# A change to a kernel

A Trainium2 kernel in raw Bass. Each change is traced through the code before it is run; then its result is given, and at the end why.

## The inputs

From the reference program:

~~~python
D_MODEL = 1024
BATCH = 1
SEQ = 512
DEPTH = 2
DEC_BATCH = 8
DEC_SEQ = 4
PAST_LEN = 1024
PAGE_SIZE = 128
HA_HEADS = 4
HA_DK = 128
HA_DV = 128
HB_HEADS = 8
HB_DIM = 64
HC_HEADS = 4
HC_DK = 128
HC_DV = 128
CONV_W = 4
PEER_HEADS = 8
PEER_TOPK = 16
N_KEYS = 128
N_EXPERTS = N_KEYS * N_KEYS
PEER_QDIM = 256
LIN_CHUNK = 64
Q_BLOCK = 128
PEER_BLOCK = 128
EPS = 1e-6
A_W = HA_HEADS * HA_DK
A_V = HA_HEADS * HA_DV
B_W = HB_HEADS * HB_DIM
C_K = HC_HEADS * HC_DK
C_V = HC_HEADS * HC_DV
CONV_CH = 2 * C_K + C_V
IN_WIDTH = 2 * A_W + 2 * A_V + 3 * B_W + HB_HEADS + 2 * C_K + 2 * C_V + 2 * HC_HEADS + 3 * D_MODEL
kernel_name = "hybrid_hgrn2_fox_gdn_peer_adaln_step"
~~~

The reference program's inputs, by name, type and shape:

~~~text
x_prompt: float32 [1, 512, 1024]
x_sample: float32 [8, 4, 1024]
c_prompt: float32 [1, 1024]
c_sample: float32 [8, 1024]
cache_fox_k: float32 [2, 80, 128, 8, 64]
cache_fox_v: float32 [2, 80, 128, 8, 64]
cache_fox_logf: float32 [2, 80, 128, 8]
page_table: int32 [8, 8]
state_hgrn: float32 [2, 8, 4, 128, 128]
state_gdn: float32 [2, 8, 4, 128, 128]
state_gdn_conv: float32 [2, 8, 3, 1536]
w_ada: float32 [2, 1024, 6144]
b_ada: float32 [2, 6144]
norm_mix: float32 [2, 1024]
norm_ffn: float32 [2, 1024]
w_in: float32 [2, 1024, 8720]
hgrn_lb_logits: float32 [2, 512]
hgrn_norm: float32 [2, 128]
fox_b_f: float32 [2, 8]
fox_q_norm: float32 [2, 64]
fox_k_norm: float32 [2, 64]
gdn_conv_w: float32 [2, 4, 1536]
gdn_a_log: float32 [2, 4]
gdn_dt_bias: float32 [2, 4]
gdn_norm: float32 [2, 128]
w_br_a: float32 [2, 512, 1024]
w_br_b: float32 [2, 512, 1024]
w_br_c: float32 [2, 512, 1024]
w_out: float32 [2, 1024, 1024]
peer_w_q: float32 [2, 1024, 2048]
peer_keys: float32 [2, 2, 128, 128]
peer_u: float32 [2, 16384, 1024]
peer_v: float32 [2, 16384, 1024]
~~~

## The kernel

This version passes the check below. Parts that the changes do not touch are left out, as marked.

~~~python
import numpy as np
import concourse.bass as bass
from concourse import mybir
ALU = mybir.AluOpType
ACT = mybir.ActivationFunctionType
F32 = mybir.dt.float32
U32 = mybir.dt.uint32
I32 = mybir.dt.int32
AX = mybir.AxisListType
P = 128
DM = 1024
DC = DM // P
L = 2
TP, NSEQ, TS = 512, 8, 4
TSA = NSEQ * TS
T = TP + TSA
HT = T // 2
NT = TP // P
H = 4
HB = 8
PAST, PAGE = 1024, 128
NPG = PAST // PAGE
EPS = 1e-6
NK = 128
KT = 16
JS = 2
NEG = -1e30
LOWEST = -3.0e38
S_F, S_K, S_Q, S_GA, S_ZC, S_I, S_QC, S_KC, S_VC, S_QB, S_KB, S_VB = (4 * i for i in range(12))
S_MG, S_QP, S_XSQ, S_SC, S_CD = 12, 12, 28, 36, 40
NSLOT = 48
RING = 4
G_ADA, G_Z, G_GT, G_BR, G_OUT, G_Q = 12, 11, 6, 4, 2, 4
B_Z = G_ADA
B_GT = B_Z + G_Z
B_BR = B_GT + G_GT
B_OUT = B_BR + G_BR
B_Q = B_OUT + G_OUT
G_W = B_Q + G_Q
G_U, G_V = 32, 32
G_ALL = G_W + 2 * G_U + G_V
NGT = 24
GM_SEQ, GM_CONV, GM_GDN = 40, 160, 46
def gate_at(p, k):
    return GM_SEQ + GM_CONV + GM_GDN * p + GM_GDN * k // 18
def gate_tile(n):
    return (B_GT * RING) + n // 3 * 5 + (0, 2, 3)[n % 3]
def branch_tile(n):
    return (B_GT * RING) + n // 2 * 5 + (1, 4)[n % 2]
CN = {}
# ... lines 51 to 56 left out
NCN = _o
PR = {}
# ... lines 59 to 63 left out
NPR = _o
C_CN = NSLOT * T
C_W = C_CN + NCN
NTILE = 13
C_SQ = C_W + NTILE * 512
TD = 2 * P
TG = T - TD
C_OH = NK * TD
C_ROW = C_OH + 4 * 512
C_DOT = C_ROW + 2 * DM
NAR = 37408
BLOCKS = (0, 4, 1, 2, 3)
PCOL = (TD, TD + P, 0, P, 2 * TD)
GCOL = {0: 0, 1: P, 4: 2 * P, 2: 288, 3: 288 + P}
C_SC = {0: 18432, 4: 20480, 1: 20992, 2: 23040, 3: 25088}
C_CD = 27136
C_TK = 29184
NROW = 2 * P + TSA
assert C_SQ + 4 * T <= NAR and C_DOT + TG <= NAR
def gathered(n):
    return (0, n) if n < P else (1, n - P) if n < 2 * P else (4, n - 2 * P)
def shape_constants():
# ... lines 86 to 88 left out
    def put(name, a):
        o, w = CN[name]
        a = np.asarray(a, np.float32).reshape(a.shape[0], -1)
        assert a.shape[1] == w, name
        c[:a.shape[0], o:o + w] = a
# ... lines 94 to 123 left out
def build(nc, a, o):
    sb = lambda name, shape, dt=F32: nc.alloc_sbuf_tensor(name, shape, dt)
    AR = sb("arena", [P, NAR])
    xT = sb("xT", [P, DC, T])
    hflat = sb("hT", [P, DC * T])
    hT = hflat[:, :].rearrange("p (c t) -> p c t", c=DC)
    hD = hflat[:, 0:DC * TD].rearrange("p (c t) -> p c t", c=DC)
    hG = hflat[:, DC * TD:DC * T].rearrange("p (c t) -> p c t", c=DC)
    ring = sb("ring", [P, RING, DC, P])
    ident = sb("ident", [P, P])
    ones = sb("ones", [P, P])
    iota = sb("iota", [P, P])
    MOD = sb("MOD", [P, 48, 9])
    PRM = sb("PRM", [P, NPR])
    cT = sb("cT", [P, DC, 9])
    LB = sb("LB", [P, L, H])
    LBC = sb("LBC", [P, 2, H])
    RO = sb("RO", [P, 3, T])
    epsc = sb("epsc", [P, 3])
    pcol = sb("pcol", [P, 3])
    rs8 = sb("rs8", [P, 2, HB])
    PS = nc.alloc_psum_tensor("PS", [P, 8, 512], F32)
    def slots(i, n):
        return AR[:, i * T:(i + n) * T].rearrange("p (s t) -> p s t", t=T)
    ZALL = slots(0, NSLOT)
    W = [AR[:, C_W + 512 * i:C_W + 512 * (i + 1)] for i in range(NTILE)]
    wide = lambda i, n: AR[:, C_W + 512 * i:C_W + 512 * i + n]
    SQ = [AR[:, C_SQ + T * i:C_SQ + T * (i + 1)] for i in range(4)]
    cn = lambda n: AR[:, C_CN + CN[n][0]:C_CN + CN[n][0] + CN[n][1]]
# ... lines 153 to 155 left out
    KBETA, QE = Is, GAs
    RRt = slots(0, 8)
    R_L, R_B, R_G, R_F, R_E, R_D, R_X, R_Y = (RRt[0:16, i, :] for i in range(8))
    ZS = RO[0:16, 0, :]
    XSQ = slots(S_XSQ, 8)
    MT = AR[0:9, 0:6 * DM]
    MG = slots(S_MG, 8)
    QP = slots(S_QP, 16)
    halves = lambda ap: ap.rearrange("p (a b) -> p a b", a=2)
    pair = lambda b: PS[:, b:b + 2, 0:HT]
    WB = AR[:, 0:NK * TD].rearrange("p (i t) -> p i t", t=TD)
    WBt = AR[:, 0:NK * TD].rearrange("p (i t) -> p t i", t=TD)
    ROf = RO[:, :, :].rearrange("p j t -> p (j t)")
    ROd = ROf[:, 0:3 * TD].rearrange("p (j t) -> p j t", j=3)
    GW = ROf[:, 3 * TD:3 * TD + 544]
    IDX = ROf[:, 3 * TD + 544:3 * TD + 544 + TG].bitcast(U32)
    DOT = AR[:, C_DOT:C_DOT + TG]
    ROW = [AR[:, C_ROW:C_ROW + DM], AR[:, C_ROW + DM:C_ROW + 2 * DM],
           hflat[:, DC * TD:DC * TD + DM], hflat[:, DC * TD + DM:DC * TD + 2 * DM]]
    SG = [AR[:, C_ROW + 4 * TG * i:C_ROW + 4 * TG * (i + 1)].rearrange("p (i t) -> p i t", t=TG) for i in range(2)]
    GB = [AR[:, C_OH + TD * i:C_OH + TD * (i + 1)] for i in range(8)]
    EIX = {0: hflat[:, DC * T - 2 * P:DC * T - P], 1: hflat[:, DC * T - P:DC * T], 4: AR[:, C_DOT + TG:C_DOT + TG + TSA]}
    vrows = nc.dram_tensor("v_rows", [NK * NK, DM], F32, kind="Internal").ap()
    vlaid = vrows.rearrange("(g r j) (d n) -> g d j r n", r=8, j=NK, n=P)
    gate_rows = nc.dram_tensor("gate_tiles", [NGT, P, T], F32, kind="Internal").ap()
    GST = [SQ[2][:, 0:HT], SQ[2][:, HT:T]]
    GIN = [ZALL[:, 20 + b, :] for b in range(6)]
    gelus = nc.dram_tensor("gelu_rows", [NK * NK * TG, 1], F32, kind="Internal").ap()
    gstore = gelus.rearrange("(k i j t) o -> k j i (t o)", i=4, j=NK, t=TG)
    HTK = {0: PS[:, 0:2, :], 1: PS[:, 4:6, :], 4: PS[:, 6:8, :]}
    htk = lambda blk: HTK[blk].rearrange("p a b -> p (a b)")
    YT = {0: AR[:, C_OH:C_OH + DM], 1: AR[:, C_OH + DM:C_OH + 2 * DM], 4: AR[:, C_OH:C_OH + DM]}
    DIJ = {2: AR[:, C_TK + 1792:C_TK + 1792 + 2 * P], 3: AR[:, C_TK + 2048:C_TK + 2048 + 2 * P]}
    OHJ = [AR[:, C_OH + 512 * i:C_OH + 512 * (i + 1)].rearrange("p (t j) -> p t j", t=4) for i in range(2)]
    OHI = [AR[:, C_OH + 1024 + 512 * i:C_OH + 1024 + 512 * (i + 1)].rearrange("p (t j) -> p t j", t=4) for i in range(2)]
    EGL = RO[:, 2, 400:448].rearrange("p (h n) -> p h n", h=H)
    CT = RO[:, 1, 0:400].rearrange("p (n k r) -> p n k r", n=5, k=5)
    nmx = sb("nmx", [P, 3])
    RC = sb("RC", [P, 4])
    rtmp = sb("rtmp", [P, TSA])
    CO = RO[:, 2, 0:324].rearrange("p (n t) -> p n t", n=12)
    iota16 = iota[:, 0:16]
    NTS = [(i * P, P) for i in range(NT)] + [(TP, TSA)]
    init_ld, init_v, init_c = (nc.alloc_semaphore(n) for n in ("init_loads", "init_bounds", "init_silu"))
    class Sig:
        def __init__(self, name, n, first=0):
            self.sem, self.n, self.first, self.name = nc.alloc_semaphore(name), n, first, name
        def at(self, l, k):
            return l * self.n + (k + self.first)
    sem = nc.alloc_semaphore
# ... lines 206 to 221 left out
    HN = ([(S_Q + h, "sel1", h, 1, "hg") for h in range(4)],
# ... lines 223 to 225 left out
    HN_BASE, HN_ROWS = (0, 4, 12), (4, 8, 20)
    HN_SCALE = (1.0 / P, 1.0, 1.0 / P)
# ... lines 228 to 250 left out
    gi_ld = [Sig(f"gate_loaded{b}", 16 * NGT // 6) for b in range(6)]
    mg_mm, mg_sg, mg_v = Sig("merge_branch_a_mm", 8), Sig("merge_gate", 24), Sig("merged", 24, 4)
    wo_v = Sig("out_added", 8, 2)
    qj_s = Sig("query_ready", 16, 2)
    sc_mm, sc_s, sc_us = Sig("key_scores_mm", 5), Sig("key_scores_ready", 5), Sig("key_scores_used", 5)
    tk_v, sx_e, rt_v = Sig("best_centred", 1), Sig("best_exp", 1), Sig("routes_ready", 1)
    ex_r = Sig("expert_picks_known", 1)
    vn_ld = Sig("v_rows_laid", 16 * NK)
    sg_s = Sig("gelu_rows_staged", 32)
    ag_st = [Sig(f"gelu_rows_stored{b}", 16 * 16) for b in range(2)]
    el_ld = [Sig(f"picked_gelu_loaded{c}", 16 * TSA) for c in range(NROW // TSA)]
    a_v = Sig("expert_act_ready", NK, 8)
    rr_mm, rr_s = Sig("routes_t_mm", 2), Sig("routes_t_ready", 2)
    oi_v, oh_mm, w_ev = Sig("onehots_ready", 64), Sig("weights_mm", 64), Sig("weights_ready", 64, 2)
    gl_s = Sig("expert_gelu", 256, 2)
    yd_v = Sig("dense_out_added", 8, 2)
    row_ld = [Sig(f"expert_row_loaded{b}", 16 * NROW // 4) for b in range(4)]
    row_us = Sig("expert_row_used", NROW)
    ya_v, ya_s, yt_mm = Sig("gathered_out_ready", 3), Sig("gathered_out_copied", 3), Sig("gathered_out_t_mm", 3)
    y_v = Sig("layer_done", 1, 1)
    PTAB = RO[0:1, 2, 448:512].bitcast(I32)
    LG = AR[:, 6 * T:6 * T + 1056]
    k_pages = lambda q: AR[:, 12 * T + (q % 2) * 4096:12 * T + (q % 2 + 1) * 4096].rearrange("p (c s) -> p c s", c=4)
    probs1 = lambda q: AR[:, 12 * T + 8192 + (q % 2) * 1056:12 * T + 8192 + (q % 2 + 1) * 1056]
    def v_page(q, pg):
        o_ = C_W + (8 + pg) * 512 if q % 2 == 0 else pg * 512 if pg < 6 else C_W + (5 + pg - 6) * 512
        return AR[:, o_:o_ + 512]
    def tiles_in(l, k):
        return (l * G_ALL + k + 1) * 16
    def tiles_used(l, k):
        return l * G_ALL + k + 1
# ... lines 282 to 284 left out
    def _(sp):
        with sp.Fori(0, L) as l:
# ... lines 287 to 290 left out
            for n in range(G_Z * RING):
# ... lines 292 to 294 left out
                for m in range(3 * n, min(3 * n + 3, NK)):
                    g8, d = m // DC, m % DC
                    sp.dma_start(vlaid[g8, d], a["uv"][l * 256 + (NK + d * 16 + g8)]).then_inc(vn_ld.sem, 16)
            def gate_store(n, hf):
                sp.wait_ge(gt_s.sem, gt_s.at(l, 2 * n + hf + 1))
                sp.nop(nofuse=True)
                sp.dma_start(gate_rows[n][:, hf * HT:(hf + 1) * HT], GST[hf]).then_inc(gt_st[hf].sem, 16)
            def branch_load(n):
                sp.wait_ge(ring_used[n % 4], l * G_ALL + B_BR + n // 4)
                sp.dma_start(ring[:, n % 4, :, :], a["wst"][l * (G_W * RING) + branch_tile(n)]).then_inc(ring_full[n % 4], 16)
# ... lines 305 to 330 left out
            def gate_load(n):
                if n >= 6:
                    sp.wait_ge(mg_v.sem, mg_v.at(l, n - 5))
                    sp.nop(nofuse=True)
                sp.dma_start(GIN[n % 6], gate_rows[n]).then_inc(gi_ld[n % 6].sem, 16)
# ... lines 336 to 355 left out
    def _(g):
        for dst, src in ((xT[:, :, :], a["x"]), (ident[:, :], a["id"]), (ones[:, :], a["ones"]), (iota[:, :], a["iota"]),
                         (cT[:, :, :], a["c"]), (LB[:, :, :], a["lb"])):
# ... lines 359 to 374 left out
        with g.Fori(0, L) as l:
# ... lines 376 to 417 left out
                if q >= 2:
                    g.wait_ge(qo_mm.sem, qo_mm.at(l, q - 1))
                    g.nop(nofuse=True)
                for pg in range(NPG):
                    r = g.value_load(PTAB[0:1, q * NPG + pg:q * NPG + pg + 1], min_val=0, max_val=a["ck"].shape[1] - 1)
                    g.dma_start(v_page(q, pg), a["cvv"][l, r]).then_inc(vc_ld[q % 2].sem, 16)
            with g.Fori(0, 16) as k:
                for b in range(2):
                    g.wait_ge(sg_s.sem, sg_s.at(l, k * 2 + (b + 1)))
                    g.dma_start(gstore[k * 2 + b], SG[b]).then_inc(ag_st[b].sem, 16)
            for b in range(2):
                g.wait_ge(ag_st[b].sem, ag_st[b].at(l, 16 * 16))
                g.nop(nofuse=True)
            g.wait_ge(ex_r.sem, ex_r.at(l, 1))
            g.nop(nofuse=True)
            def picked_gelu(n):
                blk, k = gathered(n)
                g.indirect_dma_start(DOT[:, GCOL[blk] + k:GCOL[blk] + k + 1], None, gelus,
                                     bass.IndirectOffsetOnAxis(ap=EIX[blk][:, k:k + 1].bitcast(U32), axis=0)).then_inc(el_ld[n // TSA].sem, 16)
            for n in range(2 * TSA):
                picked_gelu(n)
            g.wait_ge(vn_ld.sem, vn_ld.at(l, 16 * NK))
            g.nop(nofuse=True)
            for n in range(NROW):
                if n + 2 * TSA < NROW:
                    picked_gelu(n + 2 * TSA)
                blk, k = gathered(n)
                if n >= 4:
                    g.wait_ge(row_us.sem, row_us.at(l, n - 3))
                    g.nop(nofuse=True)
                g.indirect_dma_start(ROW[n % 4], None, vrows,
                                     bass.IndirectOffsetOnAxis(ap=IDX[:, GCOL[blk] + k:GCOL[blk] + k + 1], axis=0)).then_inc(row_ld[n % 4].sem, 16)
        g.wait_ge(y_v.sem, y_v.at(L - 1, 1))
        g.nop(nofuse=True)
        g.dma_start(o["x"], xT[:, :, :]).then_inc(out_st.sem, 16)
        g.wait_ge(out_st.sem, L * 16 * 6 + 16)
        g.wait_ge(ss_st.sem, L * ss_st.n)
    @block.tensor
    def _(pe):
        mm = nc.tensor.matmul
        tr = nc.tensor.transpose
        def spread(row):
            return ident[0:16, row:row + 1].to_broadcast([16, P])
        def chunk_mm(dst, w, src):
            for hf in range(2):
                for c in range(DC):
                    i = mm(dst[:, hf, :], w[:, c, :], src[:, c, hf * HT:(hf + 1) * HT], start=(c == 0), stop=(c == DC - 1))
            return i
        def norm_mm(l, n, src):
            pe.wait_ge(sq_r.sem, sq_r.at(l, n + 1))
            pe.nop(nofuse=True)
            for hf in range(2):
                for c in range(DC):
                    i = mm(PS[:, 4 + hf, 0:HT], ones[:, :], src[:, c, hf * HT:(hf + 1) * HT], start=(c == 0), stop=(c == DC - 1))
            i.then_inc(ms_mm.sem, 1)
# ... lines 473 to 496 left out
        with pe.Fori(0, L) as l:
# ... lines 498 to 541 left out
            def z_tile(k, s):
                pe.wait_ge(ring_full[s], tiles_in(l, k + B_Z))
                pe.wait_ge(z_ev.sem, z_ev.at(l, k * 4 + (s - 1)))
                chunk_mm(pair(2 * (s % 2)), ring[:, s, :, :], hT).then_inc(ring_used[s], 1)
# ... lines 546 to 643 left out
                def four(bank, lhs, rhs):
                    for h in range(H):
                        ho = slice(h * w, (h + 1) * w)
                        i = mm(PS[0:w, bank, ho], lhs[0:w, ho], rhs[0:w, ho], start=True, stop=True)
                    return i
# ... lines 649 to 799 left out
            def fox_scores(j):
                i, h = j // HB, j % HB
                hp, N = slice(64 * (h % 2), 64 * (h % 2) + 64), (i + 1) * P
                if j >= 3:
                    pe.wait_ge(fs_ex.sem, fs_ex.at(l, j - 2))
                    pe.nop(nofuse=True)
                b = (0, 1, 7)[j % 3]
                mm(PS[:, b, 0:N], QBs[hp, h // 2, i * P:(i + 1) * P], KBs[hp, h // 2, 0:N], start=True, stop=False)
                mm(PS[:, b, i * P:N], ident[:, :], cn("neg"), start=False, stop=False, skip_group_check=True)
                mm(PS[:, b, 0:N], cn("nsel")[0:16, h:h + 1].to_broadcast([16, P]), R_F[:, 0:N], start=False, stop=True).then_inc(fs_mm.sem, 1)
            def fox_probs_t(j):
                pe.wait_ge(fs_ex.sem, fs_ex.at(l, j + 1))
                pe.nop(nofuse=True)
                if j >= 2:
                    pe.wait_ge(fp_cp.sem, fp_cp.at(l, j - 1))
                    pe.nop(nofuse=True)
                for k in range(j // HB + 1):
                    t_ = tr(PS[:, 2 + j % 2, k * P:(k + 1) * P], W[5 + j % 2][:, k * P:(k + 1) * P], ident[:, :])
                t_.then_inc(fp_mm.sem, 1)
            def fox_out(j):
                i, h = j // HB, j % HB
                pe.wait_ge(fp_cp.sem, fp_cp.at(l, j + 1))
                pe.nop(nofuse=True)
                if h == 0 and i >= 2:
                    pe.wait_ge(fn_r.sem, fn_r.at(l, i - 1))
                    pe.nop(nofuse=True)
                for k in range(i + 1):
                    t_ = mm(PS[:, 4 + i % 2, h * 64:(h + 1) * 64], W[7 + j % 2][:, k * P:(k + 1) * P], W[k][:, h * 64:(h + 1) * 64],
                            start=(k == 0), stop=(k == i))
                t_.then_inc(fo_mm.sem, 1)
            def fox_out_t(i):
                pe.wait_ge(fn_r.sem, fn_r.at(l, i + 1))
                pe.nop(nofuse=True)
                if i:
                    pe.wait_ge(ft_cp.sem, ft_cp.at(l, i))
                    pe.nop(nofuse=True)
                for c in range(4):
                    t_ = tr(PS[:, 6, c * P:(c + 1) * P], W[10][:, c * P:(c + 1) * P], ident[:, :])
                t_.then_inc(ft_mm.sem, 1)
# ... lines 839 to 854 left out
            QBD = wide(2, 1024).rearrange("p (q c m) -> p q c m", q=NSEQ, c=4)
# ... lines 856 to 870 left out
            def seq_out(q):
                pe.wait_ge(qn_r.sem, qn_r.at(l, q + 1))
                pe.nop(nofuse=True)
                if q:
                    pe.wait_ge(qt_cp.sem, qt_cp.at(l, q))
                    pe.nop(nofuse=True)
                for c in range(4):
                    i = mm(PS[:, 5, c * TS:(c + 1) * TS], W[0][0:32, c * P:(c + 1) * P], cn("selt")[0:32, :], start=True, stop=True)
                i.then_inc(qt_mm.sem, 1)
            seq_scores(0)
            for q in range(NSEQ):
                pe.wait_ge(qs_ex.sem, qs_ex.at(l, q + 1))
                pe.nop(nofuse=True)
                for k in range(8):
                    tr(PS[:, 3, k * 32:(k + 1) * 32], probs1(q)[0:32, k * P:(k + 1) * P], ident[0:32, 0:32])
                tr(PS[0:32, 3, 256:288], probs1(q)[0:32, PAST:PAST + 32], ident[0:32, 0:32]).then_inc(qp_mm.sem, 1)
                if q + 1 < NSEQ:
                    seq_scores(q + 1)
# ... lines 889 to 952 left out
            def expert_dots(src, n, k, s, first):
                pe.wait_ge(ring_full[s], tiles_in(l, k + (G_W + first)))
                pe.wait_ge(gl_s.sem, gl_s.at(l, k * 4 + (first * 4 + s - 1)))
                for c in range(DC):
                    i = mm(PS[:, 2 + s % 2, 0:n], ring[:, s, c, :], src[:, c, :], start=(c == 0), stop=(c == DC - 1))
                i.then_inc(ring_used[s], 1)
# ... lines 959 to 967 left out
            with pe.Fori(0, 16) as k:
                for s in range(RING):
# ... lines 970 to 973 left out
                    for j in range(4):
                        i = mm(PS[:, 6 + b, j * P:(j + 1) * P], OHJ[b][:, j, :], OHI[b][:, j, :], start=True, stop=True)
                    i.then_inc(oh_mm.sem, 1)
            with pe.Fori(0, G_U) as k:
                for s in range(RING):
                    expert_dots(hD, TD, k, s, G_U)
            pe.wait_ge(a_v.sem, a_v.at(l, NK))
            pe.nop(nofuse=True)
            def out_chunk(d, b):
                pe.wait_ge(yd_v.sem, yd_v.at(l, d * 2 + (b - 1)))
                for k in range(4):
                    for s in range(RING):
                        pe.wait_ge(ring_full[s], tiles_in(l, (d * 2 + b) * 4 + k + (G_W + 2 * G_U)))
                        for j in range(8):
                            row = (k * 4 + s) * 8 + j
                            i = mm(PS[:, 2 + b, 0:TD], ring[:, s, j, :], WB[:, row, :], start=(row == 0), stop=(row == NK - 1))
                        i.then_inc(ring_used[s], 1)
            def turned(n, blk):
                pe.wait_ge(ya_s.sem, ya_s.at(l, n + 1))
                pe.nop(nofuse=True)
                for c in range(DC):
                    src = YT[blk][:, c * P:(c + 1) * P]
                    if blk < NT:
                        i = tr(HTK[blk][:, c // 4, (c % 4) * P:(c % 4 + 1) * P], src, ident[:, :])
                    else:
                        for q in range(4):
                            i = mm(HTK[4][:, 0, c * TSA:(c + 1) * TSA], src, ident[:, q * TSA:(q + 1) * TSA], start=(q == 0), stop=(q == 3))
                i.then_inc(yt_mm.sem, 1)
            with pe.Fori(0, 3) as d:
                for b in range(2):
                    out_chunk(d, b)
            out_chunk(3, 0)
            turned(0, 0)
            turned(1, 1)
            out_chunk(3, 1)
            turned(2, 4)
    NV = nc.vector
    @block.vector
    def _(v):
        tt, ts, stt, cp = NV.tensor_tensor, NV.tensor_scalar, NV.scalar_tensor_tensor, NV.tensor_copy
        bc = lambda ap, shape: ap.to_broadcast(shape)
        NV.memset(epsc[:, 0:1], EPS)
        NV.memset(epsc[:, 2:3], 1.0)
        v.wait_ge(init_ld, 16 * 6)
        tt(W[1][:, 0:P], ident[:, :], iota[:, :], ALU.mult)
        v.drain()
        NV.tensor_reduce(pcol[:, 0:1], W[1][:, 0:P], AX.X, ALU.add)
        v.drain()
        cp(W[1][:, 0:1].bitcast(U32), pcol[:, 0:1])
        ts(pcol[:, 1:2], pcol[:, 0:1], float(P), None, ALU.add)
        v.drain()
        ts(W[1][:, 0:1].bitcast(U32), W[1][:, 0:1].bitcast(U32), TSA - 1, None, ALU.bitwise_and)
        v.drain()
        cp(pcol[:, 2:3], W[1][:, 0:1].bitcast(U32))
        v.drain()
        ts(pcol[:, 2:3], pcol[:, 2:3], float(2 * P), None, ALU.add)
        v.drain()
        cp(wide(0, 4), LB[:, 0, :])
        for i in range(1, L):
            v.drain()
            tt(wide(0, 4), wide(0, 4), LB[:, i, :], ALU.max)
        v.drain()
        tt(LB[:, :, :], LB[:, :, :], bc(wide(0, 4).unsqueeze(1), [P, L, 4]), ALU.subtract)
        v.drain().then_inc(init_v, 1)
        v.wait_ge(init_c, 1)
# ... lines 1039 to 1077 left out
        def headnorm(l, g):
            v.wait_ge(hn_rt.sem, hn_rt.at(l, g + 1))
            v.nop(nofuse=True)
            NV.reciprocal(SQ[3][0:HN_ROWS[g], :], SQ[3][0:HN_ROWS[g], :])
            v.drain().then_inc(hn_rc.sem, 1)
            for n, (slot, _, _, _, gain) in enumerate(HN[g]):
                v.wait_ge(hn_sp.sem, hn_sp.at(l, HN_BASE[g] + n + 1))
                v.nop(nofuse=True)
                z, ps = halves(ZALL[:, slot, :]), pair(6 - 2 * (n % 2))
                i = tt(z, z, ps, ALU.mult) if gain is None else stt(z, z, pr(gain), ps, ALU.mult, ALU.mult)
                i.then_inc(hn_ap.sem, 1)
            v.drain()
        def residual(c, g, cols, ps_ap):
            c0, n = cols
            npr = min(c0 + n, TP) - c0
            stt(xT[:, c, c0:c0 + npr], ps_ap[:, 0:npr], MOD[:, g, 0:1], xT[:, c, c0:c0 + npr], ALU.mult, ALU.add)
            if npr < n:
                tmp = rtmp[:, :].rearrange("p (q t) -> p q t", t=TS)
                tt(tmp, ps_ap[:, npr:n].rearrange("p (q t) -> p q t", t=TS), bc(MOD[:, g, 1:9].unsqueeze(2), [P, NSEQ, TS]), ALU.mult)
                v.drain()
                tt(xT[:, c, TP:T], xT[:, c, TP:T], rtmp[:, :], ALU.add)
        with v.Fori(0, L) as l:
# ... lines 1100 to 1163 left out
            def seq_update(h, base, st, decay):
                v.wait_ge(sd_mm.sem, sd_mm.at(l, base + h + 1))
                v.nop(nofuse=True)
                st3 = st.rearrange("p (q n) -> p q n", q=NSEQ)
                tt(st3, st3, bc(decay.unsqueeze(2), [P, NSEQ, P]), ALU.mult)
                v.drain()
                tt(st, st, PS[:, 6:8, :].rearrange("p a b -> p (a b)"), ALU.add)
                v.drain().then_inc(ss_up.sem, 1)
            def seq_blocks(dst, src):
                tt(dst[0:32, :].rearrange("p (q n) -> p q n", q=NSEQ), bc(src.unsqueeze(1), [32, NSEQ, P]),
                   bc(cn("sm")[0:32, :].unsqueeze(2), [32, NSEQ, P]), ALU.mult).then_inc(bd_r.sem, 1)
            v.wait_ge(hv_cp.sem, hv_cp.at(l, 5))
            v.nop(nofuse=True)
# ... lines 1177 to 1363 left out
            def fox_max(j):
                v.wait_ge(fs_mm.sem, fs_mm.at(l, j + 1))
                v.nop(nofuse=True)
                N = (j // HB + 1) * P
                NV.tensor_reduce(nmx[:, j % 3:j % 3 + 1], PS[:, (0, 1, 7)[j % 3], 0:N], AX.X, ALU.max, negate=True).then_inc(fs_nm.sem, 1)
            def fox_scale(i):
                v.wait_ge(fo_mm.sem, fo_mm.at(l, HB * (i + 1)))
                v.nop(nofuse=True)
                if i:
                    v.wait_ge(ft_mm.sem, ft_mm.at(l, i))
                    v.nop(nofuse=True)
                NV.reciprocal(rs8[:, i % 2, :], rs8[:, i % 2, :])
                v.drain()
                tt(W[10].rearrange("p (h d) -> p h d", h=HB), PS[:, 4 + i % 2, :].rearrange("p (h d) -> p h d", h=HB),
                   bc(rs8[:, i % 2, :].unsqueeze(2), [P, HB, 64]), ALU.mult).then_inc(fn_r.sem, 1)
            fox_max(0)
            fox_max(1)
# ... lines 1381 to 1392 left out
            QBD = wide(2, 1024).rearrange("p (q c m) -> p q c m", q=NSEQ, c=4)
# ... lines 1394 to 1404 left out
            def seq_max(q):
                v.wait_ge(qs_mm.sem, qs_mm.at(l, q + 1))
                v.nop(nofuse=True)
                NV.tensor_reduce(nmx[0:32, q % 2:q % 2 + 1], PS[0:32, 0:3, :].rearrange("p a b -> p (a b)")[:, 0:PAST + TSA], AX.X, ALU.max, negate=True).then_inc(qs_nm.sem, 1)
            seq_max(0)
            for q in range(NSEQ):
# ... lines 1411 to 1424 left out
                stt(W[0][0:32, :].rearrange("p (h d) -> p h d", h=HB), PS[0:32, 4, :].rearrange("p (h d) -> p h d", h=HB),
                    rs8[0:32, q % 2, 0:1], bc(cn("md")[0:32, :].unsqueeze(2), [32, HB, 64]), ALU.mult, ALU.mult).then_inc(qn_r.sem, 1)
            v.drain().then_inc(ob_r.sem, 1)
            with v.Fori(0, 2) as kc:
# ... lines 1429 to 1452 left out
                    residual(k * 4 + s, k * 4 + (16 + s), (0, HT), ps[:, 0, :])
                    residual(k * 4 + s, k * 4 + (16 + s), (HT, HT), ps[:, 1, :])
                    v.drain().then_inc(wo_v.sem, 1)
            norm(l, 1, 24, 32)
            order = {0: 0, 1: 1, 4: 2}
            def rows(n0, n1):
                for n in range(n0, n1):
                    blk, k = gathered(n)
                    buf, act_ = ROW[n % 4], DOT[:, GCOL[blk] + k:GCOL[blk] + k + 1]
                    if n % TSA == 0:
                        cols = slice(GCOL[blk] + k, GCOL[blk] + k + TSA)
                        v.wait_ge(el_ld[n // TSA].sem, el_ld[n // TSA].at(l, 16 * TSA))
                        v.nop(nofuse=True)
                        tt(DOT[:, cols], DOT[:, cols], GW[:, cols], ALU.mult)
                        v.drain()
                    v.wait_ge(row_ld[n % 4].sem, row_ld[n % 4].at(l, 16 * (n // 4 + 1)))
                    v.nop(nofuse=True)
                    if k == 0:
                        i = ts(htk(blk), buf, act_, None, ALU.mult)
                    else:
                        v.wait_ge(row_us.sem, row_us.at(l, n))
                        v.nop(nofuse=True)
                        i = stt(htk(blk), buf, act_, htk(blk), ALU.mult, ALU.add)
                    i.then_inc(row_us.sem, 1)
            def top16(src, val, idx, n):
                for j in range(n):
                    NV.max(val[:, j, 0:8], src[:, j, :])
                v.drain()
                for j in range(n):
# ... lines 1482 to 1491 left out
            def topk(n, p):
# ... lines 1493 to 1495 left out
                SC = AR[:, C_SC[p]:C_SC[p] + 256 * nh].rearrange("p (j n) -> p j n", n=P)
                CDf = AR[:, C_CD:C_CD + 256 * nh].rearrange("p (h n) -> p h n", h=nh)
                CD = AR[:, C_CD:C_CD + 256 * nh].rearrange("p (h a b) -> p h a b", h=nh, a=16)
                SV, SI, SIf = (cut(256 * q, 2 * m).rearrange("p (j k) -> p j k", k=16) for q in range(3))
                BV, BP = (cut(768 + 128 * q, m).rearrange("p (h k) -> p h k", k=16) for q in range(2))
                BA, BB, AF, BF = (cut(1024 + 128 * q, m) for q in range(4))
                IJ = (cut(1536, m), cut(1664, m)) if p in order else (DIJ[p][:, 0:P], DIJ[p][:, P:2 * P])
# ... lines 1503 to 1540 left out
            SM = AR[:, C_TK:C_TK + 68]
# ... lines 1542 to 1549 left out
            for g in range(64):
                b = g % 2
                if g >= 2:
                    v.wait_ge(oh_mm.sem, oh_mm.at(l, g - 1))
                    v.nop(nofuse=True)
                for j in range(4):
                    t_ = 4 * g + j
                    ts(OHJ[b][:, j, :], iota[:, :], ROd[:, 1, t_:t_ + 1], None, ALU.is_equal)
                    i = ts(OHI[b][:, j, :], iota[:, :], ROd[:, 0, t_:t_ + 1], ROd[:, 2, t_:t_ + 1], ALU.is_equal, ALU.mult)
                i.then_inc(oi_v.sem, 1)
            v.wait_ge(ring_used[RING - 1], tiles_used(l, G_W + G_U - 1))
            v.nop(nofuse=True)
            for n, blk in enumerate((0, 1, 4)):
                cp(EIX[blk], IDX[:, GCOL[blk]:GCOL[blk] + (P if blk < NT else TSA)])
                v.drain()
                ts(EIX[blk].bitcast(U32), EIX[blk], float(TG), pcol[:, n:n + 1], ALU.mult, ALU.add)
            v.drain().then_inc(ex_r.sem, 1)
            at = 0
            def upto(n1):
                nonlocal at
                rows(at, n1)
                at = max(at, n1)
            v.wait_ge(w_ev.sem, w_ev.at(l, 64))
            v.nop(nofuse=True)
            for i_ in range(NK):
                v.wait_ge(gl_s.sem, gl_s.at(l, NK + i_ + 1))
                v.nop(nofuse=True)
                tt(WB[:, i_, :], WB[:, i_, :], GB[i_ % 8], ALU.mult).then_inc(a_v.sem, 1)
                if i_ >= 24:
                    upto((i_ - 23) * 5 // 4)
            def dense_out(c):
                v.wait_ge(ring_used[RING - 1], tiles_used(l, G_W + 2 * G_U + 4 * c + 3))
                v.nop(nofuse=True)
                z = xT[:, c, TD:TP]
                stt(z, PS[:, 2 + c % 2, 0:TD], MOD[:, 40 + c, 0:1], z, ALU.mult, ALU.add).then_inc(yd_v.sem, 1)
            def gathered_out(blk):
                v.wait_ge(yt_mm.sem, yt_mm.at(l, order[blk] + 1))
                v.nop(nofuse=True)
                if blk < NT:
                    for c in range(DC):
                        z = xT[:, c, blk * P:(blk + 1) * P]
                        stt(z, HTK[blk][:, c // 4, (c % 4) * P:(c % 4 + 1) * P], MOD[:, 40 + c, 0:1], z, ALU.mult, ALU.add)
                else:
# ... lines 1593 to 1613 left out
    def _(s_):
        act = nc.scalar.activation
        copy = lambda out, in_: act(out, in_, ACT.Copy)
# ... lines 1617 to 1622 left out
        def norm(l, n):
            act(XSQ, xT[:, :, :], ACT.Square).then_inc(sq_r.sem, 1)
            if n == 0:
                with s_.Fori(0, G_ADA) as k:
                    for b in range(2):
                        s_.wait_ge(ring_used[2 * b + 1], tiles_used(l, k))
                        copy(MT[:, bass.ds((k * 2 + b) * 256, 256)], PS[0:9, b, 0:2 * P]).then_inc(ad_s.sem, 1)
            s_.wait_ge(ms_mm.sem, ms_mm.at(l, n + 1))
            act(halves(SQ[0]), pair(4), ACT.Sqrt, bias=epsc[:, 0:1], scale=1.0 / DM).then_inc(rt_r.sem, 1)
        def headnorm(l, g, bias):
            base, R = HN_BASE[g], HN_ROWS[g]
            for n, (slot, _, _, _, _) in enumerate(HN[g]):
                if n >= 2:
                    s_.wait_ge(hn_mm.sem, hn_mm.at(l, base + n - 1))
                act(SQ[n % 2], ZALL[:, slot, :], ACT.Square).then_inc(hn_sq.sem, 1)
            s_.wait_ge(hn_mm.sem, hn_mm.at(l, base + len(HN[g])))
            act(halves(SQ[3][0:R, :]), PS[0:R, 4:6, 0:HT], ACT.Sqrt, bias=bias[0:R, :], scale=HN_SCALE[g]).then_inc(hn_rt.sem, 1)
        with s_.Fori(0, L) as l:
            s_.wait_ge(y_v.sem, y_v.at(l, 0))
            norm(l, 0)
            s_.wait_ge(zs_mm.sem, zs_mm.at(l, 1))
            copy(halves(ZS), PS[0:16, 6:8, 0:HT]).then_inc(zs_r.sem, 1)
            for n in range(4):
                s_.wait_ge(ring_used[n], tiles_used(l, B_Z))
                act(halves(Fs[:, n, :]), pair(2 * (n % 2)), ACT.Sigmoid)
                act(halves(Ks[:, n, :]), pair(2 * (n % 2)), ACT.Sigmoid, scale=-1.0).then_inc(z_ev.sem, 1)
            with s_.Fori(0, 3) as k:
                for b in range(4):
                    s_.wait_ge(ring_used[b], tiles_used(l, k + (B_Z + 1)))
                    act(halves(ZALL[:, k * 4 + (S_Q + b), :]), pair(2 * (b % 2)), ACT.Silu).then_inc(z_ev.sem, 1)
            with s_.Fori(0, 7) as k:
                for b in range(4):
                    s_.wait_ge(ring_used[b], tiles_used(l, k + (B_Z + 4)))
                    copy(halves(ZALL[:, k * 4 + (S_I + b), :]), pair(2 * (b % 2))).then_inc(z_ev.sem, 1)
            for p in range(5):
                w = NTS[p][1]
# ... lines 1659 to 1661 left out
                copy(W[5 + p % 2][0:w, :], PS[0:w, 2 * (p % 2), :])
                copy(W[7 + p % 2][0:w, :], PS[0:w, 2 * (p % 2) + 1, :]).then_inc(hv_cp.sem, 1)
            gate_done = 0
            def gates_staged(m1):
                nonlocal gate_done
                for u in range(gate_done, m1 // DC):
                    n, hf = u // 2, u % 2
                    if n:
                        s_.wait_ge(gt_st[hf].sem, gt_st[hf].at(l, 16 * n))
                    if hf:
                        s_.wait_ge(ring_used[n % 4], tiles_used(l, B_GT + n // 4))
                    else:
                        s_.wait_ge(gt_mm.sem, gt_mm.at(l, n + 1))
                    copy(GST[hf], PS[:, 2 + hf, 0:HT]).then_inc(gt_s.sem, 1)
                gate_done = max(gate_done, m1 // DC)
            gates_staged(8 * H)
            s_.wait_ge(hn_go.sem, hn_go.at(l, 1))
            headnorm(l, 0, epsc[:, 0:1])
            s_.wait_ge(cv_v.sem, cv_v.at(l, 1))
            act(slots(S_QC, 12)[:, :, TP:T], wide(2, 384).rearrange("p (n t) -> p n t", n=12), ACT.Silu).then_inc(cv_s.sem, 1)
            for n in range(12):
                s_.wait_ge(cv_v.sem, cv_v.at(l, n + 2))
                act(ZALL[:, S_QC + n, 0:TP], SQ[n % 2][:, 0:TP], ACT.Silu).then_inc(cv_s.sem, 1)
                gates_staged(8 * H + 8 * (3 * (n + 1) // 4))
            s_.wait_ge(rw_u.sem, rw_u.at(l, 1))
# ... lines 1687 to 1698 left out
            for p in range(5):
# ... lines 1700 to 1703 left out
                s_.wait_ge(g_v.sem, g_v.at(l, M0 + 1))
                act(Wn(0), Wn(0), ACT.Exp).then_inc(g_s.sem, 1)
                for m, dst, b in ((3, 5, 7), (4, 7, 4), (5, 5, 6), (6, 6, 1), (8, 10, 0)):
                    if p < NT:
                        gates_staged(gate_at(p, m - 1))
                    s_.wait_ge(g_mm.sem, g_mm.at(l, M0 + m))
                    copy(Wn(dst), bk(b)).then_inc(g_s.sem, 1)
                if p < NT:
                    gates_staged(gate_at(p, 15))
                s_.wait_ge(g_mm.sem, g_mm.at(l, M0 + 16))
                copy(W[1][:, 0:n4], PS[:, 4, 0:n4]).then_inc(g_s.sem, 1)
                if p < NT:
                    gates_staged(gate_at(p, 16))
                    s_.wait_ge(g_mm.sem, g_mm.at(l, M0 + 17))
                    copy(W[11][:, :], PS[:, 5, :]).then_inc(g_s.sem, 1)
                    gates_staged(gate_at(p, 18))
                else:
                    for h in range(H):
                        s_.wait_ge(gu_mm.sem, gu_mm.at(l, h + 1))
                        copy(W[11][0:32, h * P:(h + 1) * P], PS[0:32, 5, h * P:(h + 1) * P]).then_inc(gu_s.sem, 1)
            s_.wait_ge(hn_go.sem, hn_go.at(l, 2))
            headnorm(l, 2, cn("hb3"))
            for p in range(5):
                w = NTS[p][1]
                s_.wait_ge(fv_mm.sem, fv_mm.at(l, p + 1))
                copy(W[p][0:w, :], PS[0:w, p % 2, :]).then_inc(fv_cp.sem, 1)
            for j in range(4 * HB):
                i, h = j // HB, j % HB
                if h == 4 and i:
                    s_.wait_ge(ft_mm.sem, ft_mm.at(l, i))
                    copy(QBs[:, :, (i - 1) * P:i * P], PS[:, 6, :].rearrange("p (c t) -> p c t", c=4)).then_inc(ft_cp.sem, 1)
                s_.wait_ge(fs_nm.sem, fs_nm.at(l, j + 1))
                if j >= 2:
# ... lines 1737 to 1739 left out
            s_.wait_ge(ft_mm.sem, ft_mm.at(l, 4))
            copy(QBs[:, :, 3 * P:4 * P], PS[:, 6, :].rearrange("p (c t) -> p c t", c=4)).then_inc(ft_cp.sem, 1)
            def seq_exp(q):
                s_.wait_ge(qs_nm.sem, qs_nm.at(l, q + 1))
                act(probs1(q)[0:32, :], PS[0:32, 0:3, :].rearrange("p a b -> p (a b)")[:, 0:PAST + TSA], ACT.Exp,
                    bias=nmx[0:32, q % 2:q % 2 + 1], accum_out=rs8[0:32, q % 2, 0:1]).then_inc(qs_ex.sem, 1)
            def seq_copy(q):
                s_.wait_ge(qt_mm.sem, qt_mm.at(l, q + 1))
                copy(QBs[:, :, TP + q * TS:TP + (q + 1) * TS], PS[:, 5, 0:16].rearrange("p (c t) -> p c t", c=4)).then_inc(qt_cp.sem, 1)
            seq_exp(0)
            for q in range(NSEQ):
# ... lines 1751 to 1757 left out
            with s_.Fori(0, 2) as kc:
                for m in range(12):
                    s_.wait_ge(gi_ld[m % 6].sem, gi_ld[m % 6].at(l, kc * 32 + 16 * (m // 6 + 1)))
                    act(GIN[m % 6], GIN[m % 6], ACT.Sigmoid).then_inc(mg_sg.sem, 1)
            s_.wait_ge(wo_v.sem, wo_v.at(l, 8))
            norm(l, 1)
            with s_.Fori(0, 4) as k:
                for b in range(4):
                    s_.wait_ge(ring_used[b], tiles_used(l, k + B_Q))
                    slot = ZALL[:, k * 4 + (S_QP + b), :]
                    copy(slot[:, 0:TD], PS[:, 2 * (b % 2), 0:TD])
                    copy(slot[:, TD:T], PS[:, 2 * (b % 2) + 1, 0:TG]).then_inc(qj_s.sem, 1)
            for n, p in enumerate(BLOCKS):
                bank, w = 4 * (n % 2), 2048 if p < NT else 512
                s_.wait_ge(sc_mm.sem, sc_mm.at(l, n + 1))
                copy(AR[:, C_SC[p]:C_SC[p] + w], PS[:, bank:bank + 4, :].rearrange("p a b -> p (a b)")[:, 0:w]).then_inc(sc_s.sem, 1)
            def staged(k, b, j):
                if j == 0:
                    s_.wait_ge(ag_st[b].sem, ag_st[b].at(l, k * 16))
                s_.wait_ge(ring_used[j], tiles_used(l, k * 2 + (G_W + b)))
                act(SG[b][:, j, :], PS[:, 2 + j % 2, 0:TG], ACT.Gelu_apprx_tanh).then_inc(gl_s.sem, 1)
                if j == 3:
                    s_.drain().then_inc(sg_s.sem, 1)
            with s_.Fori(0, 7) as k:
                for b in range(2):
                    for j in range(4):
                        staged(k, b, j)
            s_.wait_ge(tk_v.sem, tk_v.at(l, 1))
            act(GW, GW, ACT.Exp).then_inc(sx_e.sem, 1)
            for b in range(2):
                for j in range(4):
                    staged(7, b, j)
            for n, p in enumerate((2, 3)):
                s_.wait_ge(rr_mm.sem, rr_mm.at(l, n + 1))
                copy(ROd[:, :, n * P:(n + 1) * P], PS[:, p + 2, 0:3 * P].rearrange("p (j t) -> p j t", j=3)).then_inc(rr_s.sem, 1)
            with s_.Fori(0, 8) as k:
                for b in range(2):
                    for j in range(4):
                        staged(k + 8, b, j)
                        g = k * 8 + (b * 4 + j)
                        s_.wait_ge(oh_mm.sem, oh_mm.at(l, g + 1))
                        copy(WBt[:, bass.ds(g * 4, 4), :], PS[:, 6 + j % 2, :].rearrange("p (t i) -> p t i", t=4)).then_inc(w_ev.sem, 1)
            with s_.Fori(0, 16) as k:
                for b in range(2):
                    for j in range(4):
                        s_.wait_ge(ring_used[j], tiles_used(l, k * 2 + (G_W + G_U + b)))
                        s_.wait_ge(a_v.sem, a_v.at(l, k * 8 + (b * 4 + j + 1 - 8)))
                        act(GB[b * 4 + j], PS[:, 2 + j % 2, 0:TD], ACT.Gelu_apprx_tanh).then_inc(gl_s.sem, 1)
            def gathered_copy(n, blk):
                s_.wait_ge(ya_v.sem, ya_v.at(l, n))
                copy(YT[blk], htk(blk)).then_inc(ya_s.sem, 1)
            s_.wait_ge(a_v.sem, a_v.at(l, NK))
            gathered_copy(1, 0)
            gathered_copy(2, 1)
            s_.wait_ge(yt_mm.sem, yt_mm.at(l, 1))
            gathered_copy(3, 4)
    block_cm.__exit__(None, None, None)
def kernel(**inp):
    import concourse.bacc as bacc
    from concourse.bass_utils import run_bass_kernel_spmd
    A = {k: np.asarray(v) for k, v in inp.items()}
    f32 = np.float32
    C = np.ascontiguousarray
    def fm(x):
        n = x.ndim
        x = x.reshape(x.shape[:-1] + (x.shape[-1] // P, P))
        return np.moveaxis(x, (-1, -2), (n - 2, n - 1))
    xs = np.concatenate([A["x_prompt"].reshape(TP, DM), A["x_sample"].reshape(TSA, DM)], 0)
    cs = np.concatenate([A["c_prompt"], A["c_sample"]], 0)
    def tiles(w):
        n = w.shape[2] // P
        return w.reshape(L, DC, P, n, P).transpose(0, 3, 2, 1, 4)
# ... lines 1830 to 1832 left out
    col, at = {}, 0
# ... lines 1834 to 1850 left out
    def put(name, x):
        b0, w_ = PR[name]
        prm[:, :x.shape[1], b0:b0 + w_] = x
# ... lines 1854 to 1884 left out
    a = {k: nc.dram_tensor(f"in_{k}", v.shape, mybir.dt.from_np(v.dtype), kind="ExternalInput").ap() for k, v in ins.items()}
    o = {k: nc.dram_tensor(f"out_{k}", s, F32, kind="ExternalOutput").ap() for k, s in outs.items()}
# ... lines 1887 to 1889 left out
    def rows(x):
        return np.moveaxis(x, -3, -1).swapaxes(-3, -2).reshape(x.shape[:-3] + (x.shape[-1], -1))
# ... lines 1892 to 1903 left out
~~~

## The check

Each version is built for the chip and then run in the instruction-level simulator with its race detector on. The run must end, and the outputs must be finite and agree with the reference within bounds. A version can fail by a data race, a semaphore race, a deadlock, NaN or inf, wrong values, a read of memory that it has not written, or a refusal by the build. The simulator fills memory that was never written with NaN and refuses most reads of bytes that still belong to an earlier tile.

## Change 1, to the kernel above

~~~diff
--- before.py
+++ after.py
@@ -140,7 +140,7 @@
     LBC = sb("LBC", [P, 2, H])
     RO = sb("RO", [P, 3, T])
     epsc = sb("epsc", [P, 3])
-    pcol = sb("pcol", [P, 3])
+    pcol = sb("pcol", [P, 2])
     rs8 = sb("rs8", [P, 2, HB])
     PS = nc.alloc_psum_tensor("PS", [P, 8, 512], F32)
     def slots(i, n):
@@ -173,15 +173,17 @@
     ROW = [AR[:, C_ROW:C_ROW + DM], AR[:, C_ROW + DM:C_ROW + 2 * DM],
            hflat[:, DC * TD:DC * TD + DM], hflat[:, DC * TD + DM:DC * TD + 2 * DM]]
     SG = [AR[:, C_ROW + 4 * TG * i:C_ROW + 4 * TG * (i + 1)].rearrange("p (i t) -> p i t", t=TG) for i in range(2)]
-    GB = [AR[:, C_OH + TD * i:C_OH + TD * (i + 1)] for i in range(8)]
+    GB = [AR[:, C_OH + TD * i:C_OH + TD * (i + 1)] for i in range(4)]
+    mask4 = AR[:, C_DOT + TG + TSA:C_DOT + TG + 2 * TSA]
+    EB = [AR[:, C_OH + 1024 + 512 * i:C_OH + 1024 + 512 * (i + 1)].rearrange("p (k t) -> p k t", k=4) for i in range(2)]
     EIX = {0: hflat[:, DC * T - 2 * P:DC * T - P], 1: hflat[:, DC * T - P:DC * T], 4: AR[:, C_DOT + TG:C_DOT + TG + TSA]}
     vrows = nc.dram_tensor("v_rows", [NK * NK, DM], F32, kind="Internal").ap()
     vlaid = vrows.rearrange("(g r j) (d n) -> g d j r n", r=8, j=NK, n=P)
     gate_rows = nc.dram_tensor("gate_tiles", [NGT, P, T], F32, kind="Internal").ap()
     GST = [SQ[2][:, 0:HT], SQ[2][:, HT:T]]
     GIN = [ZALL[:, 20 + b, :] for b in range(6)]
-    gelus = nc.dram_tensor("gelu_rows", [NK * NK * TG, 1], F32, kind="Internal").ap()
-    gstore = gelus.rearrange("(k i j t) o -> k j i (t o)", i=4, j=NK, t=TG)
+    gelus = nc.dram_tensor("gelu_rows", [NK * NK * 3, P], F32, kind="Internal").ap()
+    gstore = gelus.rearrange("(k i j b) t -> k j i (b t)", i=4, j=NK, b=3)
     HTK = {0: PS[:, 0:2, :], 1: PS[:, 4:6, :], 4: PS[:, 6:8, :]}
     htk = lambda blk: HTK[blk].rearrange("p a b -> p (a b)")
     YT = {0: AR[:, C_OH:C_OH + DM], 1: AR[:, C_OH + DM:C_OH + 2 * DM], 4: AR[:, C_OH:C_OH + DM]}
@@ -257,9 +259,10 @@
     ex_r = Sig("expert_picks_known", 1)
     vn_ld = Sig("v_rows_laid", 16 * NK)
     sg_s = Sig("gelu_rows_staged", 32)
-    ag_st = [Sig(f"gelu_rows_stored{b}", 16 * 16) for b in range(2)]
-    el_ld = [Sig(f"picked_gelu_loaded{c}", 16 * TSA) for c in range(NROW // TSA)]
-    a_v = Sig("expert_act_ready", NK, 8)
+    ag_st = [Sig(f"gelu_rows_stored{b}", 16 * 32) for b in range(2)]
+    el_ld = [Sig(f"picked_gelu_loaded{c}", 16 * NROW // 2) for c in range(2)]
+    el_us = Sig("picked_gelu_used", NROW // 4)
+    a_v = Sig("expert_act_ready", NK, 4)
     rr_mm, rr_s = Sig("routes_t_mm", 2), Sig("routes_t_ready", 2)
     oi_v, oh_mm, w_ev = Sig("onehots_ready", 64), Sig("weights_mm", 64), Sig("weights_ready", 64, 2)
     gl_s = Sig("expert_gelu", 256, 2)
@@ -424,29 +427,34 @@
             with g.Fori(0, 16) as k:
                 for b in range(2):
                     g.wait_ge(sg_s.sem, sg_s.at(l, k * 2 + (b + 1)))
-                    g.dma_start(gstore[k * 2 + b], SG[b]).then_inc(ag_st[b].sem, 16)
+                    g.dma_start(gstore[k * 2 + b][:, :, 0:2 * P], SG[b][:, :, 0:2 * P]).then_inc(ag_st[b].sem, 16)
+                    g.dma_start(gstore[k * 2 + b][:, :, 2 * P:3 * P], SG[b][:, :, TG - P:TG]).then_inc(ag_st[b].sem, 16)
             for b in range(2):
-                g.wait_ge(ag_st[b].sem, ag_st[b].at(l, 16 * 16))
+                g.wait_ge(ag_st[b].sem, ag_st[b].at(l, 16 * 32))
                 g.nop(nofuse=True)
             g.wait_ge(ex_r.sem, ex_r.at(l, 1))
             g.nop(nofuse=True)
-            def picked_gelu(n):
-                blk, k = gathered(n)
-                g.indirect_dma_start(DOT[:, GCOL[blk] + k:GCOL[blk] + k + 1], None, gelus,
-                                     bass.IndirectOffsetOnAxis(ap=EIX[blk][:, k:k + 1].bitcast(U32), axis=0)).then_inc(el_ld[n // TSA].sem, 16)
-            for n in range(2 * TSA):
-                picked_gelu(n)
+            def picked_gelus(lot):
+                if lot >= 2:
+                    g.wait_ge(el_us.sem, el_us.at(l, lot - 1))
+                    g.nop(nofuse=True)
+                for j in range(4):
+                    blk, k = gathered(4 * lot + j)
+                    g.indirect_dma_start(EB[lot % 2][:, j, :], None, gelus,
+                                         bass.IndirectOffsetOnAxis(ap=EIX[blk][:, k:k + 1].bitcast(U32), axis=0)).then_inc(el_ld[lot % 2].sem, 16)
+            picked_gelus(0)
+            picked_gelus(1)
             g.wait_ge(vn_ld.sem, vn_ld.at(l, 16 * NK))
             g.nop(nofuse=True)
             for n in range(NROW):
-                if n + 2 * TSA < NROW:
-                    picked_gelu(n + 2 * TSA)
                 blk, k = gathered(n)
                 if n >= 4:
                     g.wait_ge(row_us.sem, row_us.at(l, n - 3))
                     g.nop(nofuse=True)
                 g.indirect_dma_start(ROW[n % 4], None, vrows,
                                      bass.IndirectOffsetOnAxis(ap=IDX[:, GCOL[blk] + k:GCOL[blk] + k + 1], axis=0)).then_inc(row_ld[n % 4].sem, 16)
+                if n % 4 == 3 and n // 4 + 2 < NROW // 4:
+                    picked_gelus(n // 4 + 2)
         g.wait_ge(y_v.sem, y_v.at(L - 1, 1))
         g.nop(nofuse=True)
         g.dma_start(o["x"], xT[:, :, :]).then_inc(out_st.sem, 16)
@@ -1020,13 +1028,10 @@
         NV.tensor_reduce(pcol[:, 0:1], W[1][:, 0:P], AX.X, ALU.add)
         v.drain()
         cp(W[1][:, 0:1].bitcast(U32), pcol[:, 0:1])
-        ts(pcol[:, 1:2], pcol[:, 0:1], float(P), None, ALU.add)
         v.drain()
         ts(W[1][:, 0:1].bitcast(U32), W[1][:, 0:1].bitcast(U32), TSA - 1, None, ALU.bitwise_and)
         v.drain()
-        cp(pcol[:, 2:3], W[1][:, 0:1].bitcast(U32))
-        v.drain()
-        ts(pcol[:, 2:3], pcol[:, 2:3], float(2 * P), None, ALU.add)
+        cp(pcol[:, 1:2], W[1][:, 0:1].bitcast(U32))
         v.drain()
         cp(wide(0, 4), LB[:, 0, :])
         for i in range(1, L):
@@ -1459,12 +1464,18 @@
                 for n in range(n0, n1):
                     blk, k = gathered(n)
                     buf, act_ = ROW[n % 4], DOT[:, GCOL[blk] + k:GCOL[blk] + k + 1]
-                    if n % TSA == 0:
-                        cols = slice(GCOL[blk] + k, GCOL[blk] + k + TSA)
-                        v.wait_ge(el_ld[n // TSA].sem, el_ld[n // TSA].at(l, 16 * TSA))
+                    if n % 4 == 0:
+                        cols, b = slice(GCOL[blk] + k, GCOL[blk] + k + 4), n // 4 % 2
+                        x0, own = (0, ident[:, :]) if blk < NT else (P - TSA, mask4)
+                        v.wait_ge(el_ld[b].sem, el_ld[b].at(l, 64 * (n // 8 + 1)))
                         v.nop(nofuse=True)
+                        picks = EB[b][:, :, x0:P]
+                        tt(picks, picks, bc(own.unsqueeze(1), [P, 4, P - x0]), ALU.mult)
+                        v.drain()
+                        NV.tensor_reduce(DOT[:, cols], picks, AX.X, ALU.add)
+                        v.drain()
                         tt(DOT[:, cols], DOT[:, cols], GW[:, cols], ALU.mult)
-                        v.drain()
+                        v.drain().then_inc(el_us.sem, 1)
                     v.wait_ge(row_ld[n % 4].sem, row_ld[n % 4].at(l, 16 * (n // 4 + 1)))
                     v.nop(nofuse=True)
                     if k == 0:
@@ -1559,10 +1570,13 @@
                 i.then_inc(oi_v.sem, 1)
             v.wait_ge(ring_used[RING - 1], tiles_used(l, G_W + G_U - 1))
             v.nop(nofuse=True)
+            v.wait_ge(oh_mm.sem, oh_mm.at(l, 64))
+            v.nop(nofuse=True)
+            ts(mask4, iota[:, 0:TSA], pcol[:, 1:2], None, ALU.is_equal)
             for n, blk in enumerate((0, 1, 4)):
                 cp(EIX[blk], IDX[:, GCOL[blk]:GCOL[blk] + (P if blk < NT else TSA)])
                 v.drain()
-                ts(EIX[blk].bitcast(U32), EIX[blk], float(TG), pcol[:, n:n + 1], ALU.mult, ALU.add)
+                ts(EIX[blk].bitcast(U32), EIX[blk], 3.0, float(n), ALU.mult, ALU.add)
             v.drain().then_inc(ex_r.sem, 1)
             at = 0
             def upto(n1):
@@ -1574,7 +1588,7 @@
             for i_ in range(NK):
                 v.wait_ge(gl_s.sem, gl_s.at(l, NK + i_ + 1))
                 v.nop(nofuse=True)
-                tt(WB[:, i_, :], WB[:, i_, :], GB[i_ % 8], ALU.mult).then_inc(a_v.sem, 1)
+                tt(WB[:, i_, :], WB[:, i_, :], GB[i_ % 4], ALU.mult).then_inc(a_v.sem, 1)
                 if i_ >= 24:
                     upto((i_ - 23) * 5 // 4)
             def dense_out(c):
@@ -1773,7 +1787,7 @@
                 copy(AR[:, C_SC[p]:C_SC[p] + w], PS[:, bank:bank + 4, :].rearrange("p a b -> p (a b)")[:, 0:w]).then_inc(sc_s.sem, 1)
             def staged(k, b, j):
                 if j == 0:
-                    s_.wait_ge(ag_st[b].sem, ag_st[b].at(l, k * 16))
+                    s_.wait_ge(ag_st[b].sem, ag_st[b].at(l, k * 32))
                 s_.wait_ge(ring_used[j], tiles_used(l, k * 2 + (G_W + b)))
                 act(SG[b][:, j, :], PS[:, 2 + j % 2, 0:TG], ACT.Gelu_apprx_tanh).then_inc(gl_s.sem, 1)
                 if j == 3:
@@ -1801,8 +1815,8 @@
                 for b in range(2):
                     for j in range(4):
                         s_.wait_ge(ring_used[j], tiles_used(l, k * 2 + (G_W + G_U + b)))
-                        s_.wait_ge(a_v.sem, a_v.at(l, k * 8 + (b * 4 + j + 1 - 8)))
-                        act(GB[b * 4 + j], PS[:, 2 + j % 2, 0:TD], ACT.Gelu_apprx_tanh).then_inc(gl_s.sem, 1)
+                        s_.wait_ge(a_v.sem, a_v.at(l, k * 8 + (b * 4 + j + 1 - 4)))
+                        act(GB[j], PS[:, 2 + j % 2, 0:TD], ACT.Gelu_apprx_tanh).then_inc(gl_s.sem, 1)
             def gathered_copy(n, blk):
                 s_.wait_ge(ya_v.sem, ya_v.at(l, n))
                 copy(YT[blk], htk(blk)).then_inc(ya_s.sem, 1)
~~~

### Trace

1. Hunks in order.
- `pcol` shrinks from 3 columns to 2.
- `GB` goes from 8 buffers to 4. `mask4` and `EB` are new arena views. `gelus` becomes rows of 128, with a new `gstore` view.
- `ag_st` doubles its count, `el_ld` becomes two semaphores, `el_us` is new, and `a_v` has first 4.
- gpsimd: two stores per stage; `picked_gelus` in lots of four, interleaved with the row loads.
- DVE start: `pcol[:, 1:2]` now holds p & 31.
- `rows`: mask, reduce and multiply per lot of four, then `el_us`.
- DVE before `ex_r`: a wait on `oh_mm` 64, the `mask4` write, and EIX = 3*IDX + n.
- The WB multiply and the ACT gelu use four GB; `staged` waits in steps of 32.

2. Table layout. T = 544, TD = 256, TG = 288. `gstore` has 32 stages of [128, 4, 384]. The first store writes columns 0:256 and the second writes 256:384 from `SG[..., 160:288]`, so no destination element is named twice. Row number is ((k*4+i)*128+j)*3+b = 3e+b. EIX = `IDX*3.0 + n`, with n = 0, 1, 2 for blocks 0, 1, 4. The largest value is 49151, exact in fp32. For block 4 the last 32 of the 128 columns are tokens 256..287, and x0 = 96 picks them. The addresses agree.

3. Selection. Blocks 0 and 1 multiply by `ident`, so partition p keeps column p. Block 4 uses `iota[:, 0:TSA] == pcol[:, 1:2]`, i.e. column p & 31, the same token that the old third column of `pcol` named. All 128 columns of each row have been stored, so masking meets finite values. The AX.X reduce of [128,4,128] gives four DOT columns, as the slice wants.

4. DVE initialisation: does each new read follow a drain? cp to W[1], drain, bitwise_and, drain, cp to `pcol[:, 1:2]`, drain. The Trainium skill warns that same-engine reads without a wait can be stale; the drains are there. `mask4` is written before the drains of the EIX loop and of `ex_r`, so `rows` reads it settled.

5. Store counters. Each trip k adds 32 to `ag_st[b]`; `staged(k,...)` waits k*32, so 0, 32, ..., 15*32 at k = 15, and the layer total is 512, matching `16 * 32`. In trip k = 1, SG[b] is rewritten only after both stores of k = 0 have fully landed.

6. Pick counters. Lot m uses b = m % 2. Lot 0: `el_ld[0]` waits 64*(0+1) = 64. Lot 5 (n = 20): b = 1, 64*(2+1) = 192, the third lot on that semaphore. Lot 71 (n = 284): 64*36 = 2304 = 16*288/2. Two lots on one semaphore never overlap, because lot m waits `el_us` at m-1, meaning lot m-2 has been reduced. Could that wait hang? After row n = 3 gpsimd waits for `el_us` 1, which DVE gives before it needs row 0. At n = 279, lot 71 waits 70, given at row 276, which needs rows up to 275 already issued. No cycle.

7. GB ring. ACT's wait is l*128 + i+1 with 4 initial credits, so expert i waits for multiply i-4: i = 0 passes on credits, i = 4 needs one multiply, i = 127 needs 124. Slot j = i % 4 agrees with `GB[i_ % 4]`. The code that gives the initial credits is left out; it is not guessed at.

8. Address sums. C_OH = 32768, C_ROW = 34816, C_DOT = 36864. GB is 32768..33792; EB[0] is 33792..34304 and EB[1] is 34304..34816. `mask4` is 37184..37216, below NAR 37408 and past SG[1]'s end 37120 and EIX[4]'s end 37184. It lies in the SQ area used before the expert phase.

9. EB against what shared those bytes. OHI occupies 33792..34816, exactly EB. The PE reads OHI until `oh_mm` 64; DVE waits `oh_mm.at(l, 64)` before `ex_r`, and gpsimd waits `ex_r` before lot 0. That reuse is ordered. DOT under SG[1] is also safe: reduces follow `el_ld`, whose loads follow both full `ag_st` waits.

10. What else lies there? `YT = {..., 1: AR[:, C_OH + DM:C_OH + 2 * DM], ...}` is 33792..34816, again exactly EB[0] and EB[1]. Its writer is ACT: `gathered_copy(2, 1)` waits `ya_v.at(l, 2)` and runs `copy(YT[blk], htk(blk))`. Before the change these bytes were GB[4..7], finished once `a_v` reached NK. Does anything now hold the copy until EB is finished?

11. EB stays live to lot 71. Rows 256..287, block 4, are lots 64 to 71. Lot 64 is issued after row 251's load, lot 65 after row 255's, lot 66 after row 259's. DVE reduces lot 64 at n = 256. So when block 1's last row, n = 255, has been accumulated, lots 64 and 65 are in flight or sitting in EB and six more are to come. ACT waits for neither `el_ld` nor `el_us`, and gpsimd waits for no `ya_s`. The PE's `turned(1, 1)` also reads YT[1].

12. The `ya_v` increments stand in the left-out part after `gathered_out`. The printed order has three separate signals, separate PSUM pairs for the blocks, and `turned(1, 1)` ahead of `out_chunk(3, 1)` with `turned(2, 4)` after. This fits signal 2 after block 1's rows and signal 3 after block 4's. Only a second signal issued after all 288 rows would order the copy behind EB; the printed lines do not show that.

13. Consequence under that reading: ACT's write of YT[1] and the indirect DMA writes of lots 64 onward touch the same bytes with nothing between them, and DVE's in-place mask also touches them. Picks overwritten by YT data would give wrong block-4 values as well.

14. Remaining places. YT[0] and YT[4] cover GB and no byte of EB, and ACT waits `a_v` NK first. The indirect load has the same [128, row] form as the `vrows` gather. The DVE operands are SBUF fp32 starting at partition 0.

15. Weighing: counters, table indices and the OHI reuse close. The overlap of EB with YT[1] does not close on any printed line, and the race detector would meet it before values are compared. The forecast is a data race between ACT's copy of block 1 and the last pick loads, with doubt only over the unseen `ya_v` placement.

Verdict before the run: it fails with a data race (chance of passing: 22 in 100).

### Result

The version failed with a data race.

~~~text
RaceCondition: Single-core race (core 0)
WRITE(arena) without proper synchronization with prior op WRITE(arena) that updates picked_gelu_loaded1 to 2192, but this WRITE only waited on picked_gelu_loaded1 >= 2176. The prior op is SDMA packets on SWDGE queue 0 (qPoolDynamic) engines 0,1,2,3,4,5,6,7,8,9,10,11,12,13,14,15 (#781 on engine 0).
Prior Instruction I-8616 :  PL DMACopy out=[dt.float32@arena_set+34304:[[37408, 128], [1, 128]]] in=[dt.float32@gelu_rows_set:[[128, 49152], [1, 128]], dt.uint32@arena_set+37172:[[37408, 128], [1, 1]], R[Pool_last_index_8614]] queue=qPoolDynamic mode=Copy oob_is_err=True cce_op=AluOpType.bypass single_packet=False ant_dge_precooked=False  update:S[picked_gelu_loaded1]+=16
Current Instruction I-23763 : ACT Activation wait:S[gathered_out_ready]>=R[Activation_tmp_23760] out=[dt.float32@arena_set+33792:[[37408, 128], [1, 1024]]] in=[dt.float32@PS_set+2048:[[4096, 128], [1, 1024]], 0, 1, 0] func=ActivationFunctionType.Copy  update:S[gathered_out_copied]++1
~~~

## Trying a fix

Steps 10 to 13 found this. The ACT write at 33792 is YT[1]; the prior write at 34304, updating `picked_gelu_loaded1` to 2192, is lot 69's first pick in EB[1]. The awaited 2176 covers lots through 67. YT[1] needs bytes outside EB; hD's first DM columns are dead once `a_v` reaches NK.

~~~diff
--- before.py
+++ after.py
@@ -187,5 +187,5 @@
     HTK = {0: PS[:, 0:2, :], 1: PS[:, 4:6, :], 4: PS[:, 6:8, :]}
     htk = lambda blk: HTK[blk].rearrange("p a b -> p (a b)")
-    YT = {0: AR[:, C_OH:C_OH + DM], 1: AR[:, C_OH + DM:C_OH + 2 * DM], 4: AR[:, C_OH:C_OH + DM]}
+    YT = {0: AR[:, C_OH:C_OH + DM], 1: hflat[:, 0:DM], 4: AR[:, C_OH:C_OH + DM]}
     DIJ = {2: AR[:, C_TK + 1792:C_TK + 1792 + 2 * P], 3: AR[:, C_TK + 2048:C_TK + 2048 + 2 * P]}
     OHJ = [AR[:, C_OH + 512 * i:C_OH + 512 * (i + 1)].rearrange("p (t j) -> p t j", t=4) for i in range(2)]
~~~

`hflat[:, 0:DM]` lies in hD, below ROW[2] at column 2048 and EIX[0] at 4096. ACT has waited `ring_used` for every dense dot before the copy, so the PE has finished reading hD. DVE waits `yt_mm` for block 1 before the next layer can rewrite hT. No semaphore or space total changes. The remaining risk is a left-out use of hD late in the layer, or a second fault in layer 1. Chance of passing: 88 in 100.

The patched version passed the check.

The pass confirms that `YT[1]` in `hflat[:, 0:DM]` meets no other access that the check objects to; the patched version was not run on a chip. It cures the fault: the copy shares no byte with `EB`, and no wait, overlap or part of the change is given up. That DVE makes the block-1 `yt_mm` wait before the next layer rests on a left-out call of `gathered_out`.

## Why change 1 failed

Two views of the same bytes need an order between every use of one and the next write through the other. Before the change `GB[4]` to `GB[7]` lay under `YT[1]`, and `a_v.at(l, NK)` protected the copy, since DVE had finished with them. A chip is exposed too (not run): the Trainium skill says a DMA has landed only at its full semaphore count, so picks or `YT[1]` could be overwritten.

The trace in hindsight. Steps 10 and 11 decided it: `YT[1]` equals `EB`, and ACT waits on neither `el_ld` nor `el_us`.

Step 13 is false in "lots 64 onward touch the same bytes with nothing between them": the message credits ACT with 2176 on `picked_gelu_loaded1`, so lots 65 and 67 had been waited for. Step 12's "signal 2 after block 1's rows" rested on left-out lines. The 2176 means DVE had passed the lot-67 wait at n = 268, not merely n = 255. Step 12's "Only a second signal issued after all 288 rows" asks for too much: a signal after the reduce of lot 71, at n = 284, would already order the copy.

Step 8's "lies in the SQ area" also rests on a base whose parts are not printed. Step 14's "fp32" is not exact: `EIX[blk].bitcast(U32)`, `IDX` and the bitcast `W[1]` are U32 operands.

The doubt over whether `ya_v` 2 follows all 288 rows is settled: it does not cover lot 69. The patched version leaves that signal where it was and passes, because the copy no longer needs it to cover `EB`.

To carry over. When a new view takes over bytes that other views name, list every alias of those bytes. Check that the new view's first write is ordered after their earlier uses, and that each later write through an alias is ordered after the new view's uses.
